# A change to a kernel

A Trainium2 kernel in raw Bass. Each change is traced through the code before it is run; then its result is given, and at the end why.

## The inputs

From the reference program:

~~~python
D_MODEL = 1024
BATCH = 1
SEQ = 256
DEPTH = 1
GRID_W = 64
CTX_LEN = 256
N_HEADS = 4
D_KEY = D_MODEL // 2
D_VAL = D_MODEL
HEAD_K = D_KEY // N_HEADS
HEAD_V = D_VAL // N_HEADS
DECAY_RANK = 16
DECAY_TAU = 16.0
CHUNK = 64
D_CONV = D_MODEL
CONV_W = 3
D_FF = ((-(-8 * D_MODEL // 3)) + 255) // 256 * 256
EPS = 1e-6
IN_SPLITS = (D_KEY, D_KEY, D_VAL, D_VAL, 2 * DECAY_RANK, D_CONV, D_CONV, D_CONV, D_MODEL, D_MODEL)
N_IN = sum(IN_SPLITS)
Q_BLOCK = 128
D_FF_2 = 2816
FFN_RES_WEIGHT = 0.5
ADA_SUBLAYERS = 3
ADA_WIDTH = ADA_SUBLAYERS * 3 * D_MODEL
MLA_HEADS = 8
MLA_Q_RANK = 256
MLA_KV_RANK = 128
MLA_NOPE = 64
MLA_ROPE = 32
MLA_V = 64
ROPE_THETA = 10000.0
CA_HEADS = 8
CA_HEAD_DIM = 64
CA_LEFT_CHUNKS = 8
CA_BAND = CA_LEFT_CHUNKS + 1
MAX_REL_DIST = 256
CA_WIDTH = CA_HEADS * CA_HEAD_DIM
MLA_OUT_WIDTH = MLA_HEADS * MLA_V
W_IN_COLS = MLA_Q_RANK + MLA_KV_RANK + MLA_ROPE + 3 * CA_WIDTH + 2 * D_MODEL
NEG_INF = -1e30
_drawn_inputs = setup_inputs
def setup_inputs(seed=0):
    out = dict(first_inputs(seed))
    for name, value in second_inputs(seed + 1).items():
        if name != "x":
            out[name + "_2"] = value
    return out
def setup_inputs(seed=0):
    import zlib
    import numpy as np
    out = dict(_drawn_inputs(seed))
    spreads = {}
    factors = {'ctx': 2.909,
     'c_ctx': 4.092,
     'b_ada': 4.261,
     'g_mix': 6.292,
     'w_dec_up': 3.168,
     'b_dec': 38.377,
     'g_head': 64.0,
     'g_ffn': 29.118,
     'g_final': 2.794,
     'mla_q_norm_2': 8.0,
     'mla_kv_norm_2': 3.252,
     'rel_bias_2': 4.617,
     'ffn2_norm_2': 3.999}
    for name, (base, spread) in spreads.items():
        noise = np.random.default_rng([zlib.crc32(name.encode()), seed]).standard_normal(out[name].shape)
        drawn = base * np.exp(spread * noise) if base else spread * noise
        out[name] = __import__('jax').numpy.asarray(drawn.astype(out[name].dtype))
    for name, factor in factors.items():
        out[name] = (out[name] * factor).astype(out[name].dtype)
    return out
~~~

## The kernel

This version passes the check below. Parts that the changes do not touch are left out, as marked.

~~~python
import math
from contextlib import ExitStack
import concourse.bass as bass
from concourse import mybir
F32 = mybir.dt.float32
F32R = mybir.dt.float32r
U32 = mybir.dt.uint32
I32 = mybir.dt.int32
ALU = mybir.AluOpType
ACT = mybir.ActivationFunctionType
AX = mybir.AxisListType
P = 128
D = 1024
# ... lines 14 to 17 left out
H1, HK, HV = 4, 128, 256
RANK = 16
CH = 64
NC = T // CH
# ... lines 22 to 46 left out
U_K, U_V, U_Q, U_CB = (P1.index((s, 0)) for s in ("k", "v", "q", "cb"))
TOKEN_MAJOR = ("v", "g", "mix_out", "ql", "kl", "cv", "out2")
def unit_banks(base, plan):
    banks, held, before = [], {}, []
    for n, (kind, m) in enumerate(plan):
        if n == 0:
            b = [0]
        elif kind in DUAL:
            b = [4, 7] if n % 2 == 0 else [5, 6]
        elif kind in ("uq", "ukv"):
            b = [0, 1, 2, 3]
        elif kind in ("bra", "brb"):
# ... lines 59 to 82 left out
for _kind in ("mla", "ca"):
    JOBS += [(_kind, 0, (0, 2, 4, 6)), (_kind, 0, (1, 3, 5, 7))]
    JOBS += [(_kind, 1, hs) for hs in ((0, 2), (1, 3), (4, 6), (5, 7))]
NJ = len(JOBS)
ADA = []
for _blk, _col in ((0, 2), (0, 3), (0, 4), (0, 5),
                   (1, 0), (1, 1), (1, 2), (1, 3), (1, 4),
                   (1, 5), (1, 6), (1, 7),
                   (1, 8)):
    ADA += [(_blk, _col * D + 256 * n) for n in range(4)]
NADA1, NADAF, NADA2 = 16, 10, 12
ADA_P2 = NADA1 + 2 * NADAF
ADA_LAST = ADA_P2 + NADA2
MOD_STEP = {4: 0, 5: 1, 7: 2, 9: 3, 11: 4, 13: 5, 16: 6, 18: 7, 21: 8, 24: 9, 26: 10, 28: 11, 30: 12, 32: 13, 34: 14, 36: 15}
ADA_FFN = [n for n in range(len(ADA)) if NADA1 <= n < ADA_P2 or n >= ADA_LAST]
ADA_MIX = [n for n in range(len(ADA)) if n not in ADA_FFN]
LAST_STEPS = (0, NF - 4, NF - 3, NF - 2)
def ada_pos(n):
    return n if n < NADA1 else n - NADA1 if n < ADA_P2 else n - ADA_P2
GATE_UNITS = [0, 12, 24, 36, 48]
NORM_UNITS = {2: (4, 8), 3: (16, 20), 4: (28, 32), 5: (40, 44)}
# ... lines 104 to 109 stand in the diff
def build(nc, a, out):
    with ExitStack() as ctx:
        def sb(name, shape, dt=F32):
            return ctx.enter_context(nc.sbuf_tensor(name, shape, dt))
        def sem(name):
            return ctx.enter_context(nc.semaphore(name))
        X = sb("X", [P, TT, D])
        raw = [sb(f"raw{i}", [P, KD * UC]) for i in range(RING)]
        whi = [sb(f"whi{i}", [P, KD * UC], F32R) for i in range(RING)]
        wlo = [sb(f"wlo{i}", [P, KD * UC], F32R) for i in range(RING)]
        ada_raw = sb("ada_raw", [P, KD, UC])
        A_both = sb("A_both", [P, KD, 2, T], F32R)
        A_hi, A_lo = A_both[:, :, 0, :], A_both[:, :, 1, :]
        B_hi = sb("B_hi", [P, KD, T], F32R)
        B_lo = sb("B_lo", [P, KD, T], F32R)
        KB = 256
        arena = sb("arena", [P, 87 * KB])
        ones = sb("ones", [P, P])
        twin = [ctx.enter_context(nc.psum_tensor(f"twin{i}", [P, 2, 512], F32)) for i in range(4)]
        bank = [twin[i // 2][:, i % 2, :] for i in range(8)]
        def at(kb, words):
            return arena[:, int(kb * KB):int(kb * KB) + words]
        def at3(kb, *shape):
            n = math.prod(shape)
            v = at(kb, n)
# ... lines 135 to 139 left out
        ident = at(85, P)
# ... lines 141 to 164 left out
        acc = at(0, 20 * UC)
        GR = at(20, D)
        ada0 = [at3(8 * j, KD, UC) for j in range(8)]
        ctxX = at3(64, TT, D)
        craw = at3(81, 3, KD)
        vrows = at(82, P)
        brows = at(82.5, P)
        dd_out = at(20, P)
        ada_flat = ada_raw[:, :, :].rearrange("p k n -> p (k n)")
        ada_half = ada_flat.rearrange("p (k n) -> p k n", k=4)
        c_wide = ada_flat[:, 0:KD * 32].rearrange("p (k s) -> p k s", k=KD)
        start_rows = [ada_flat[:, 256 + P * q:384 + P * q] for q in range(4)]
        dd_w = ada_flat[:, 768:768 + KD * P].rearrange("p (k w) -> p k w", k=KD)
        v_l = at3(24, TT, D)
        on = v_l
        v_c = at3(32, TT, D)
        sigb = at3(32, KD, T)
        qT1 = at3(40, H1, T)
        kT1 = at3(44, H1, T)
        siga = at3(40, KD, T)
        kTc = at3(48, H1, T)
        Eb = [at(52 + 2 * g, 512) for g in range(4)]
        Lb = [at(60 + 2 * g, 512) for g in range(4)]
        Qb = [at(12 + 2 * g, 512) for g in range(4)]
# ... lines 189 to 195 stand in the diff
        ones256 = at(74, 256)
        causal = [at(75, P), at(75.5, P)]
        ghb = at(76, HV)
        wdec = at3(77, 2, 512)
        T0, T1 = at(81, 512), at(83, 512)
        yT = X[:, :, :].rearrange("p t d -> p (t d)").rearrange("p (k t) -> p k t", k=KD)
        Xf = X[:, :, :].rearrange("p t d -> p (t d)")
        cbS = [Xf[:, 0:512], at(77, 512)]
        ccS = [Xf[:, 512:1024], at(79, 512)]
        uS, yS = Xf[:, 1024:1536], Xf[:, 1536:2048]
        finrow = [at(52, D), at(56, D)]
        start_h = [[at(8 * q + 2 * s, 512).rearrange("p (k t) -> p k t", k=2) for q in range(4)] for s in range(2)]
        XN = at3(24, TT, D)
        HF = at3(32, KD, T)
        sum_rows = HF[:, KD - 2:KD, :].rearrange("p k t -> p (k t)")
        sF = at(40, 512)
        hF = at(42, 512)
        yF = [at(44 + 2 * n, 512) for n in range(4)]
        aF, bF = at(60, 512), at(62, 512)
        xg = at3(44, TT, D)
        qf = at3(24, TT, H2, QH)
# ... lines 217 to 221 left out
        Pb = [at(40, 512), at(42, 512)]
# ... lines 223 to 227 left out
        Ur = at(64, 2048)
# ... lines 229 to 306 left out
        kt_sb = sem("kt_sb")
        s0_mm = sem("s0_mm")
        s0_ready = sem("s0_ready")
        kv_mm = sem("kv_mm")
        v_add = sem("v_add")
        s_scaled = sem("s_scaled")
        qm_done = sem("qm_done")
        sc_mm = sem("sc_mm")
        sc_ready = sem("sc_ready")
        ox_mm = sem("ox_mm")
# ... lines 317 to 388 left out
        def ada_landing(n):
            if n in ADA_FFN:
                return ada_landed, 16 * (ADA_FFN.index(n) + 1)
            return ada_landed_p, 16 * (ADA_MIX.index(n) + 1)
# ... lines 393 to 403 left out
        def cview(w, c0, n=UC):
            return w.rearrange("(k p) n -> p k n", p=P)[:, :, c0:c0 + n]
        def unit_source(kind, n):
# ... lines 407 to 413 left out
            if kind in first:
                w, c0 = first[kind]
                width = P if kind == "dd" else UC
                return cview(w, c0 + UC * n, width), KD, width
# ... lines 418 to 425 left out
        def ada_source(n):
            if ADA_P2 <= n < ADA_LAST:
                blk, c0 = ADA[n - n % 2]
                k = 4 * (n % 2)
                return a["w_ada_2"][0].rearrange("(p k) n -> p k n", k=KD)[:, k:k + 4, c0:c0 + 2 * UC]
            blk, c0 = ADA[n]
            w = a["w_ada"][0] if blk == 0 else a["w_ada_2"][0]
            return w.rearrange("(p k) n -> p k n", k=KD)[:, :, c0:c0 + UC]
# ... lines 434 to 436 left out
        def _(sp):
# ... lines 438 to 446 left out
            def load_ffn(f):
# ... lines 448 to 455 left out
                def piece(a, i, b, n):
                    if isinstance(i, tuple):
                        return bass.ds(lin(a, i, b), n)
                    return slice(a * i + b, a * i + b + n)
                def step(i, m):
# ... lines 461 to 463 left out
                    if f < 2:
                        n0 = NADA1 + NADAF * f
                        blk, c0 = ADA[n0 + m]
# ... lines 467 to 471 left out
                        sp.dma_start(ada_raw[:], w[:, :, piece(UC, i, c0 - UC * m, UC)]).then_inc(ada_landed, 16)
                    elif m in LAST_STEPS and i == m:
                        load_ada(ADA_LAST + LAST_STEPS.index(m))
# ... lines 475 to 488 left out
            for name, r0 in VEC.items():
# ... lines 490 to 492 left out
                sp.dma_start(vrows[r0:r0 + n, :], src).then_inc(vec_in, 16)
            for name, r0, n in (("b_ada", 0, 48), ("b_ada_2", 48, 72)):
                src = bass.AP(tensor=a[name].tensor, offset=0, ap=[[P, n], [1, P]])
                sp.dma_start(brows[r0:r0 + n, :], src).then_inc(vec_in, 16)
# ... lines 497 to 537 left out
        def norm_bank(n, b):
            return {0: (1, 2, 1, 2), 1: (4, 7, 4, 7), 2: (5, 6, 7, 2), 5: (4, 6, 7, 2)}.get(n, (4, 5, 6, 2))[b]
        def column_bank(n):
            return 7 if n in (3, 4) else 3
        def gate_bank(r):
            return {0: 6, 3: 2}.get(r, 4)
        def h_count(n, k):
            return 4 + 4 * (n - 2) + 2 * (k // 4) + k % 2 + 1
        def norm_count(n, k):
            return 8 + 8 * (n - 2) + k + 1
        def low_count(n):
            return 8 * n
        def head_group(n2, half):
            return {6: half, 7: 2 + half, 8: 4 + half, 9: 6 + half}.get(n2)
        def score_bank(j):
            return 3 if j % 2 and j < NJ - 2 else 6
        def job_slot(n2, half):
            return 2 * (n2 - 10) + half if 10 <= n2 < 18 else None
        def gla_pass(g):
            d, p = divmod(g, 2)
            return d, p, [c if d == 0 else NC - 1 - c for c in range(NC)]
# ... lines 559 to 567 stand in the diff
            return v.rearrange("p (t c) -> p t c", t=2)
        def decay_part(g, s, h):
            o = T * (g % 2) + P * h
            return twin[s][:, :, o:o + P]
        def pair3(v):
            return v.rearrange("p (h t) -> p h t", h=2)
        @block.gpsimd
        def _(pool):
            n_chain = [0]
            def link(ins):
                n_chain[0] += 1
                ins.then_inc(pool_chain, 1)
                pool.wait_ge(pool_chain, n_chain[0])
            def root(dst, src, width):
                link(nc.gpsimd.tensor_scalar(dst, src, 1.0 / width, EPS, ALU.mult, ALU.add))
                return nc.gpsimd.tensor_tensor(dst, dst, mhalf[:, 0:dst.shape[1]], ALU.pow)
            def gate_bias(r):
                blk, c0 = ADA[GATE_UNITS[r]]
                b = a["b_ada"] if blk == 0 else a["b_ada_2"]
                pool.dma_start(GR, b[0, c0:c0 + D].partition_broadcast(P)).then_inc(gr_in, 16)
            def negative_root(dst, src):
# ... lines 589 to 594 left out
            def split_norm(n):
                pool.wait_ge(part_done, 1 if n == 2 else 2)
                p0 = PARTIAL[n]
                part = ss[:, p0:p0 + TT]
                link(nc.gpsimd.tensor_scalar(part, part, EPS, None, ALU.add))
                for t in range(TT):
                    c = 2 * n + t
                    pool.wait_ge(sq_done, (4 if n == 2 else 6) + t + 1)
                    part = ss[:, p0 + t:p0 + t + 1]
                    link(nc.gpsimd.tensor_tensor(part, part, ss[:, c:c + 1], ALU.add))
                    negative_root(rstd[:, c:c + 1], part).then_inc(rstd_done, 1)
            def piece_norm(f, c0, done):
                for t in range(TT):
# ... lines 608 to 612 left out
                    negative_root(rstd[:, c0 + t:c0 + t + 1], p[0]).then_inc(done, 1)
# ... lines 614 to 655 left out
            link(nc.gpsimd.affine_select(out=causal[0][:, CH:P], in_=causal[0][:, CH:P], compare_op=ALU.is_ge,
                                         fill=0.0, base=-CH, pattern=[[0, CH]], channel_multiplier=1))
            link(nc.gpsimd.affine_select(out=causal[1][:, 0:CH], in_=causal[1][:, 0:CH], compare_op=ALU.is_ge,
                                         fill=0.0, base=CH - 1, pattern=[[0, CH]], channel_multiplier=-1))
            nc.gpsimd.memset(msk64.rearrange("p (c j) -> p c j", j=CH)[:, :, 0:1], 0.0).then_inc(consts, 1)
            pool.dma_start(ghb, a["g_head"][0].partition_broadcast(P)).then_inc(gh_in, 16)
            for i in range(4):
                for d in range(2):
                    r0 = 2 * RANK * i + RANK * d
                    pool.dma_start(wdec[r0:r0 + RANK, d, :], a["w_dec_up"][0, d]).then_inc(dec_in, 16)
# ... lines 666 to 669 left out
            for t in range(TT):
                pool.wait_ge(osq_done, t + 1)
                root(orstd[:, 4 * t:4 * t + 4], oss[:, 4 * t:4 * t + 4], HV).then_inc(orstd_done, 1)
# ... lines 673 to 685 left out
            nc.gpsimd.memset(U[0:CH, :, T - CH:T], NEG).then_inc(u_turned, 1)
# ... lines 687 to 702 left out
        def _(act):
            n_chain = [0]
            def link(ins):
                n_chain[0] += 1
                ins.then_inc(act_chain, 1)
                act.wait_ge(act_chain, n_chain[0])
# ... lines 709 to 734 left out
            def piece_squares(f):
                for t in range(TT):
                    for x in range(2):
                        j, cs = 2 * t + x, slice(512 * x, 512 * x + 512)
# ... lines 739 to 741 left out
                        if f == 0:
                            act.wait_ge(xg_piece, j + 1)
                            run(at(32 + 2 * j, 512), xg[:, t, cs], ACT.Square, scale=float(D) ** -0.5,
# ... lines 745 to 763 left out
            def start_quarter(q):
                h, ks = start_h[1][q], slice(2 * q, 2 * q + 2)
# ... lines 766 to 779 left out
            def evac1(u):
# ... lines 781 to 784 left out
                two = slice(2 * n, 2 * n + 2)
# ... lines 786 to 788 left out
                elif kind == "k":
                    run(kT1[:, two, :], b3[0])
                    run(kTc[:, two, :], b3[1]).then_inc(act_evac, 1)
                elif kind == "v":
                    run(v_l[:, :, UC * n:UC * n + UC], b3[0])
                    run(v_c[:, :, UC * n:UC * n + UC], b3[1]).then_inc(act_evac, 1)
                elif kind == "q":
                    run(qT1[:, two, :], b3[0], scale=float(HK) ** -0.5).then_inc(act_evac, 1)
                elif kind in ("cb", "cc"):
# ... lines 798 to 800 left out
                elif kind == "conv_out":
                    run(yT[:, two, :], b3[0]).then_inc(act_evac, 1)
                elif kind == "g":
# ... lines 804 to 806 left out
                elif kind in ("ga", "gb"):
# ... lines 808 to 812 left out
                elif kind == "gla_out":
                    act.wait_ge(mg_done, n + 1)
                    run(A_hi[:, two, :], (T0, T1)[n % 2].rearrange("p (m t) -> p m t", m=2)).then_inc(mghi_done, 1)
            def conv_tap(n):
                act.wait_ge(dve_evac, EV1[P1.index(("ch", n))][1])
# ... lines 818 to 821 left out
            def log_decays(g0):
                act.wait_ge(zd_mm, 2 * g0 + 4)
                for s in range(2):
                    for g in (g0, g0 + 1):
                        d, p, order = gla_pass(g)
                        E = pair3(Eb[g] if s == 0 else Lb[g])
# ... lines 828 to 831 left out
            def soft_part(g):
                act.wait_ge(z_abs, 2 * g + 4)
                for v in (Eb[g], Lb[g], Eb[g + 1], Lb[g + 1]):
                    ins = run(v, v, ACT.Exp, scale=-1.0)
                link(ins)
                for v in (Eb[g], Lb[g], Eb[g + 1], Lb[g + 1]):
                    run(v, v, ACT.Ln, bias=1.0).then_inc(z_log, 1)
            def decays(g):
                d = g // 2
                act.wait_ge(scan_done, g + 1)
                R, E = pair3(Mc[g % 2]), pair3(Eb[g])
                lo, hi = slice(0, T - 1), slice(1, T)
# ... lines 844 to 848 left out
                run(Lb[g], Ml[g % 2], ACT.Exp, scale=-1.0 / 16).then_inc(eq_done, 1)
            def key_tokens(g):
                act.wait_ge(kt_tr, g + 1)
                run(k_tok[g].rearrange("p a b c -> p (a b c)"), bank[g][:]).then_inc(kt_sb, 1)
            def ctx_key_tokens(g):
                act.wait_ge(ktc_tr, g + 1)
                run(Eb[g], bank[g][:]).then_inc(ktc_sb, 1)
            def scale_state(g, n):
                d, p, order = gla_pass(g)
                c = order[n + 1]
                S = state(g, n + 1)
                act.wait_ge(v_add, kv_order(g, n))
                for h in range(2):
                    v = S[:, HV * h:HV * h + HV]
                    ins = run(v, v, scale=alpha[:, g, h, c:c + 1])
                ins.then_inc(s_scaled, 1)
            def gla_front(u):
                if u == U_K:
                    log_decays(0)
                    soft_part(0)
                if u == U_K + 1:
                    decays(0)
                    decays(1)
                    evac1(U_K + 1)
                    log_decays(2)
                    soft_part(2)
                if u == U_V:
                    evac1(U_V)
                    decays(2)
                    decays(3)
                if u == U_V + 3:
                    for g in range(4):
                        ctx_key_tokens(g)
                if u == U_Q:
# ... lines 883 to 894 stand in the diff
                    for h in range(H1):
                        j = 4 * t + h
                        ins = run(at(52, 2048)[:, HV * j:HV * j + HV],
                                  bank[2 * t + h // 2][:, HV * (h % 2):HV * (h % 2) + HV], ACT.Square,
                                  accum_out=oss[:, j:j + 1])
                    ins.then_inc(osq_done, 1)
            def ffn(f):
                u0, n0 = BASE_FFN[f], NF * f
                def cross_part(i, u, b, o, done):
                    act.wait_ge(unit_used, lin(3, i, u))
                    run(pair3(o), twin[b // 2][:, :, T:2 * T]).then_inc(done, 1)
                def silu(i, u, b):
                    cross_part(i, u, b, aF, first_copy)
                    act.wait_ge(first_sum, lin(1, i, n0 + 1))
                    run(sF, sF, ACT.Silu).then_inc(silu_done, 1)
                    cross_part(i, u + 1, b + 2, bF, second_copy)
                def high(i, m):
                    act.wait_ge(prod_done, lin(1, i, n0 + 1))
                    run(hidden_part(B_hi, m), hF).then_inc(fhi_done, 1)
                def step(i, m):
# ... lines 915 to 926 left out
            def second():
# ... lines 928 to 931 left out
                def evac2(n2):
# ... lines 933 to 935 left out
                    two = slice(2 * n, 2 * n + 2)
# ... lines 937 to 971 left out
                for n2 in range(N2):
# ... lines 973 to 1014 left out
                    if P2[n2] in (("bra", 0), ("bra", 1)):
                        v = (siga2, sigb2)[P2[n2][1]]
                        act.wait_ge(act_evac, EV2[n2 - 1][1] if n2 == P2.index(("bra", 0)) else EV2[n2 - 2][1])
# ... lines 1018 to 1078 left out
        def _(pe):
            def mm(o, l, r, start, stop, **kw):
                return nc.tensor.matmul(o, l, r, start=start, stop=stop, **kw)
            def three(o, w, x, stat_w, first, last, **kw):
                (wh, wl), (xh, xl) = w, x
                for j, (p, q) in enumerate(((wh, xh), (wh, xl), (wl, xh))):
                    l, r = (p, q) if stat_w else (q, p)
                    ins = mm(o, l, r, first and j == 0, last and j == 2, **kw)
                return ins
            def step_product(u, o, x, half, token_major, k, start, w0=None, check=True):
# ... lines 1089 to 1091 left out
                ms = slice(P * half, P * half + P)
                if token_major:
                    w, xx = (wh[:, k, :], wl[:, k, :]), (x[0][:, k, ms], x[1][:, k, ms])
                else:
                    ws = ms if w0 is None else slice(w0, w0 + P)
                    w, xx = (wh[:, k, ws], wl[:, k, ws]), (x[0][:, k, :], x[1][:, k, :])
                return three(o, w, xx, not token_major, start, k == KD - 1, skip_group_check=not check)
# ... lines 1099 to 1112 left out
            def keep_warm(b, count):
                for _ in range(count):
                    mm(bank[b][:, 0:P], ones[:], ones[:], True, True)
# ... lines 1116 to 1135 left out
            def gate(r):
# ... lines 1137 to 1139 left out
                for x in range(2):
                    c = UC * ada_pos(g0) + 512 * x
                    ins = mm(bank[gate_bank(r) + x][:], ones[:], acc[:, c:c + 512], True, True)
                ins.then_inc(gr_mm, 1)
            def shift_and_scale(n, b):
                pe.wait_ge(*ada_done(NORM_UNITS[n][1] + 3))
                for j in range(4):
                    c = UC * ada_pos(NORM_UNITS[n][j // 2]) + 512 * (j % 2)
                    ins = mm(bank[b][32 * j:32 * j + 32, :], ones[:, 0:32], acc[:, c:c + 512], True, True)
# ... lines 1149 to 1158 left out
            def decay_products(g0):
# ... lines 1160 to 1165 left out
                for g in (g0, g0 + 1):
                    d, p, order = gla_pass(g)
                    for h in range(2):
                        for i in range(4):
                            r, c = slice(32 * i, 32 * i + 32), HK * (2 * p + h)
                            o = T * (g % 2) + P * h
                            ins = mm(bank[i][:, o:o + P], wdec[r, d, c:c + HK], dd_out[r, :], True, True)
                ins.then_inc(zd_mm, 4)
            def turn_keys(g, src, done):
                src = pair3(src)
                for t in range(TT):
                    for h in range(2):
                        c = P * (2 * t + h)
                        ins = nc.tensor.transpose(bank[g][:, c:c + P], src[:, h, P * t:P * t + P], ident)
                ins.then_inc(done, 1)
            def ctx_state(g):
                d, p, order = gla_pass(g)
                pe.wait_ge(ktc_sb, g + 1)
                if g >= 2:
                    pe.wait_ge(s0_ready, g - 1)
                for h in range(2):
                    c = HV * (2 * p + h)
                    for t in range(TT):
# ... lines 1189 to 1233 stand in the diff
                pe.wait_ge(s_scaled, kv_order(g, 2))
                for t in range(TT):
                    for h in range(2):
                        for c in (2 * t, 2 * t + 1):
                            S = state(g, order.index(c))
                            off = CH * (c % 2)
                            ins = mm(bank[2 * t + p][off:off + CH, HV * h:HV * h + HV],
                                     q3[:, h, CH * c:CH * c + CH], S[:, HV * h:HV * h + HV], False, True,
                                     skip_group_check=True)
                ins.then_inc(ox_mm, 1)
            def gla(u, half):
                if (u, half) == (U_K, 0):
                    decay_products(0)
                if (u, half) == (U_K + 1, 0):
                    decay_products(2)
                if (u, half) == (U_V + 3, 0):
                    pe.wait_ge(ek_done, 4)
                    for g in range(4):
                        turn_keys(g, Eb[g], ktc_tr)
                if (u, half) == (U_V + 3, 1):
                    for g in range(4):
                        pe.wait_ge(ktc_sb, g + 1)
                        turn_keys(g, Lb[g], kt_tr)
                slot = 2 * (u - U_Q) + half
                if slot in (0, 1):
# ... lines 1259 to 1286 stand in the diff
                    s = ring(u)
                    ws = slice(P * half, P * half + P)
                    wh = whi[s][:].rearrange("p (k w) -> p k w", k=KD)[:, k, ws]
                    wl = wlo[s][:].rearrange("p (k w) -> p k w", k=KD)[:, k, ws]
                    o = bank[b + half]
                    pair = A_both[:, k, :, :].rearrange("p s t -> p (s t)")
                    if k:
                        mm(o[:, 0:T], wl, A_hi[:, k, :], False, False, skip_group_check=True)
                        return mm(o[:], wh, pair, False, k == KD - 1, skip_group_check=True)
                    mm(o[:], wh, pair, True, False, skip_group_check=True)
                    return mm(o[:, 0:T], wl, A_hi[:, k, :], False, False, skip_group_check=True)
                def up(u, i, b):
                    pe.wait_ge(lo_ready, lin(3, i, u + 1))
                    for half in range(2):
                        for k in range(KD):
                            ins = up_step(u, b, half, k)
                    ins.then_inc(unit_used, 1)
                def first_up(u, b, before):
                    for k in range(KD):
                        pe.wait_ge(hlo_done, before + k + 1)
                        for half in range(2):
                            ins = up_step(u, b, half, k)
                    ins.then_inc(unit_used, 1)
                def down(u, i, m, first, last):
# ... lines 1311 to 1315 left out
                    for t in range(TT):
                        for x in range(2):
                            for k in range(2):
                                ts, cs = slice(P * t, P * t + P), slice(512 * x, 512 * x + 512)
                                kb = 2 * (m % 3) + k
                                ins = three(bank[2 * t + x][:], (wh[:, k, cs], wl[:, k, cs]),
                                            (B_hi[:, kb, ts], B_lo[:, kb, ts]), False,
                                            first and k == 0, last and k == 1, skip_group_check=True)
# ... lines 1324 to 1342 left out
            def second():
                def job(slot):
                    if slot < NJ:
# ... lines 1346 to 1349 left out
                        for x, h in enumerate(heads):
                            if kind == "mla":
                                l, r = qT2[0:QH, h, P * t:P * t + P], kT2[0:QH, h, 0:K]
                            else:
                                rows = slice(64 * (h % 2), 64 * (h % 2) + 64)
                                l, r = caq[rows, h // 2, P * t:P * t + P], cak[rows, h // 2, 0:K]
                            ins = mm(bank[score_bank(slot)][:, K * x:K * x + K], l, r, True, True)
# ... lines 1357 to 1365 left out
                    if 3 <= slot < NJ + 3:
# ... lines 1367 to 1371 left out
                        for x, h in enumerate(heads):
                            for kt in range(t + 1):
                                c = P * (x * (t + 1) + kt)
                                ins = mm(o[:, VD * h:VD * h + VD], pT[j % 2][:, c:c + P], v[:, kt, VD * h:VD * h + VD],
# ... lines 1376 to 1390 left out
                for n2, (kind, n) in enumerate(P2):
# ... lines 1392 to 1398 left out
                    if kind in ("uq", "ukv"):
# ... lines 1400 to 1403 left out
                        for t in range(TT):
                            ts = slice(P * t, P * t + P)
                            for x in range(2):
                                cs = slice(x * w // 2, (x + 1) * w // 2)
# ... lines 1408 to 1412 left out
                    elif kind in ("bra", "brb"):
# ... lines 1414 to 1418 left out
                        for m in range(4):
                            if m == 2 and n == 0 and not kk:
                                wait_banks(n2, BEFORE2[n2][1:], EV2)
                            for k in range(4):
                                if m == 0 and n == 0 and k % 2 == 0:
                                    pe.wait_ge(olo_done, 2 * kk + k // 2 + 1)
                                cs = slice(P * m, P * m + P)
# ... lines 1426 to 1432 left out
                    else:
# ... lines 1434 to 1437 left out
                        for half in range(2):
# ... lines 1439 to 1443 left out
                            elif (kind, n) == ("out2", 3):
# ... lines 1445 to 1452 left out
            def after_half(n2, half, job, out_group):
# ... lines 1454 to 1465 left out
                if g is not None:
                    if g < 4:
                        pe.wait_ge(rope_done, 1)
                    else:
                        pe.wait_ge(rope_done, 2)
                        pe.wait_ge(act_evac, EV2[P2.index(("ukv", 0))][1])
# ... lines 1472 to 1483 left out
                if slot is not None:
                    if slot == 0:
                        pe.wait_ge(qk_sb, 8)
                        pe.wait_ge(act_evac, EV2[P2.index(("ukv", 0))][1])
# ... lines 1488 to 1490 left out
            def start_modulation(q):
# ... lines 1492 to 1495 left out
                for k in range(KD):
                    for i in range(4):
                        x, m = divmod(i, 2)
                        ins = mm(bank[3][32 * i:32 * i + 32, 0:P], c_wide[:, k, :],
# ... lines 1500 to 1518 left out
            def decay_quarter(q):
# ... lines 1520 to 1524 left out
                for m in range(2):
                    k = 2 * q + m
                    for i in range(4):
                        x, th = 1 - i // 2, i % 2
                        ins = mm(bank[0][32 * i:32 * i + 32, 0:P], dd_w[:, k, 0:2 * RANK],
# ... lines 1530 to 1574 left out
            for u, (kind, n) in enumerate(P1):
# ... lines 1576 to 1587 left out
                for half in range(2):
# ... lines 1589 to 1595 left out
                    elif (kind, n) == ("mix_out", 3):
                        ins.then_inc(half_out, 1)
                    gla(u, half)
                if kind == "ga":
# ... lines 1600 to 1602 left out
                    for m in range(2):
                        for t in range(TT):
                            c = T * m + P * t
                            f0 = HV * n + P * m
# ... lines 1607 to 1617 left out
        def _(dve):
            n_chain = [0]
            def link(ins):
                n_chain[0] += 1
                ins.then_inc(dve_chain, 1)
                dve.wait_ge(dve_chain, n_chain[0])
            def tt(o, x, y, op):
                return nc.vector.tensor_tensor(o, x, y, op)
# ... lines 1626 to 1638 left out
            def split_part(u, part):
                dve.wait_ge(hi_ready, u + 1)
                cs = slice(0, 3 * UC) if part == 0 else slice(3 * UC, KD * UC)
                ins = rest(wlo[ring(u)][:, cs], raw[ring(u)][:, cs], whi[ring(u)][:, cs])
                if part:
# ... lines 1644 to 1692 left out
            def start_columns(q):
                k = slice(2 * q, 2 * q + 2)
                v = bank[3][:, T:T + P].rearrange("p (x k s) -> p x s k", x=2, k=2)[:, :, 0:2, :]
                both = [P, 2, 2]
# ... lines 1697 to 1701 left out
                tt(shift[:, :, k], v[:, 0], bcol[:, 2 * q:2 * q + 2].unsqueeze(1).to_broadcast(both), ALU.add)
                c = KD + 2 * q
                link(tt(scale[:, :, k], v[:, 1], bcol[:, c:c + 2].unsqueeze(1).to_broadcast(both), ALU.add))
                g = VEC["g_mix"] + 2 * q
                stt(scale[:, :, k], scale[:, :, k], 1.0, vec[:, g:g + 2].unsqueeze(1).to_broadcast(both),
                    ALU.add, ALU.mult).then_inc(start_mod, 1)
            def start_quarter(q):
                ks = slice(2 * q, 2 * q + 2)
# ... lines 1710 to 1744 left out
            def conv(n):
# ... lines 1746 to 1748 left out
                u4 = uS.rearrange("p (m r t) -> p m r t", m=2, t=CH)
                y4 = yS.rearrange("p (m r t) -> p m r t", m=2, t=CH)
                dve.wait_ge(tap_done, n + 1)
                for m in range(2):
                    y = y4[:, m, :, 1:CH]
                    ins = stt(y, u4[:, m, :, 0:CH - 1], tap(0, m), y, ALU.mult, ALU.add)
                link(ins)
                for m in range(2):
                    y = y4[:, m, :, 0:CH - 1]
                    ins = stt(y, u4[:, m, :, 1:CH], tap(2, m), y, ALU.mult, ALU.add)
# ... lines 1759 to 1764 left out
            def evac1(u):
                kind, n = P1[u]
                b = BANKS1[u]
                two = slice(2 * n, 2 * n + 2)
# ... lines 1769 to 1775 left out
                elif kind == "g":
# ... lines 1777 to 1783 left out
                    o = on[:, :, HV * n:HV * n + HV]
                    tt(o, o, T1.rearrange("p (t d) -> p t d", t=TT), ALU.mult).then_inc(gt_done, 1)
                elif kind == "ga":
# ... lines 1787 to 1789 left out
                elif kind == "gb":
                    dve.wait_ge(act_evac, EV1[u][1])
                    tt(yT[:, two, :], yT[:, two, :], sigb[:, two, :], ALU.mult).then_inc(yb_done, 1)
                elif kind == "gla_out":
# ... lines 1794 to 1802 left out
                elif kind == "mix_out" and n < 3:
                    residual(u, n, b[0], EV1[u][1], Xr)
                elif kind == "mix_out":
                    last_residual(u, b[0], Xr)
            def residual(u, n, b, count, old):
                T = (T0, T1)[n % 2].rearrange("p (t d) -> p t d", t=TT)
                cs = slice(UC * n, UC * n + UC)
# ... lines 1810 to 1818 left out
            def last_residual(u, b, old):
                n = 3
                T3 = T1.rearrange("p (t d) -> p t d", t=TT)
                cs = slice(UC * n, UC * n + UC)
# ... lines 1823 to 1835 left out
            def log_decays(g0):
                for s in range(2):
                    dve.wait_ge(z_abs, 2 * g0 + 2 * s + 2)
                    for g in (g0, g0 + 1):
                        d, p, order = gla_pass(g)
# ... lines 1841 to 1848 left out
            def sums(g):
                d = g // 2
                M, E = Mc[g % 2], Eb[g]
# ... lines 1852 to 1865 left out
                M, L = Ml[g % 2], Lb[g]
# ... lines 1867 to 1874 left out
                B3, D3 = (v.rearrange("p (c j) -> p c j", j=CH) for v in (L, M))
                link(tt(D3, B3, B3[:, :, mid:mid + 1].to_broadcast([P, 8, CH]), ALU.subtract))
                B4, D4 = (v.rearrange("p (h c j) -> p h c j", h=2, j=CH) for v in (L, M))
                first, at_, of = (0, slice(1, 4), slice(0, 3)) if d == 0 else (3, slice(0, 3), slice(1, 4))
                nc.vector.tensor_copy(alpha[:, g, :, first:first + 1], B4[:, :, first, mid:mid + 1])
                tt(alpha[:, g, :, at_], D4[:, :, of, last], B4[:, :, at_, mid], ALU.add).then_inc(d_done, 1)
            def decayed_keys(g):
                d, p = divmod(g, 2)
                dve.wait_ge(act_evac, EV1[U_K + p][1])
                dve.wait_ge(ex_done, g + 1)
                kc3, EX = kTc[:, 2 * p:2 * p + 2, :], pair3(Eb[g])
                lo, edge = (slice(0, T - 1), slice(T - 1, T)) if d == 0 else (slice(1, T), slice(0, 1))
                tt(EX[:, :, lo], EX[:, :, lo], kc3[:, :, lo], ALU.mult)
                nc.vector.tensor_copy(EX[:, :, edge], kc3[:, :, edge])
                dve.wait_ge(eq_done, g + 1)
                tt(pair3(Lb[g]), pair3(Lb[g]), kT1[:, 2 * p:2 * p + 2, :], ALU.mult).then_inc(ek_done, 1)
            def decayed_queries(p):
                dve.wait_ge(act_evac, EV1[U_Q + p][1])
                for g in (p, 2 + p):
                    tt(pair3(Qb[g]), pair3(Qb[g]), qT1[:, 2 * p:2 * p + 2, :], ALU.mult).then_inc(qm_done, 1)
            def first_state(g):
                d, p, order = gla_pass(g)
                c = order[0]
                dve.wait_ge(s0_mm, g + 1)
                for h in range(2):
                    hs = slice(HV * h, HV * h + HV)
# ... lines 1901 to 1924 stand in the diff
                    sums(0)
                    sums(1)
                if u == U_K + 1:
                    log_decays(2)
                    sums(2)
                    split(U_V + 2)
                    sums(3)
                if u == U_V:
                    for g in range(4):
                        decayed_keys(g)
            def gla_step(slot):
# ... lines 1936 to 1951 stand in the diff
                dve.wait_ge(gh_in, 16)
                for t in range(TT):
                    dve.wait_ge(orstd_done, t + 1)
                    for h in range(H1):
                        stt(on[:, t, HV * h:HV * h + HV], bank[2 * t + h // 2][:, HV * (h % 2):HV * (h % 2) + HV],
                            orstd[:, 4 * t + h:4 * t + h + 1], ghb, ALU.mult, ALU.mult).then_inc(on_done, 1)
            def ffn(f):
                u0, n0 = BASE_FFN[f], NF * f
                def product(i, b):
                    dve.wait_ge(first_copy, lin(1, i, n0 + 1))
                    if i != 0 or n0:
                        dve.wait_ge(prod_done, lin(1, i, n0))
                    tt(pair3(sF), pair3(aF), twin[b // 2][:, :, 0:T], ALU.add).then_inc(first_sum, 1)
                    dve.wait_ge(second_copy, lin(1, i, n0 + 1))
                    if i != 0 or n0:
                        dve.wait_ge(flo_done, lin(1, i, n0))
                    tt(pair3(hF), pair3(bF), twin[b // 2 + 1][:, :, 0:T], ALU.add).then_inc(second_sum, 1)
                    dve.wait_ge(second_sum, lin(1, i, n0 + 1))
                    dve.wait_ge(silu_done, lin(1, i, n0 + 1))
                    tt(hF, sF, hF, ALU.mult).then_inc(prod_done, 1)
# ... lines 1972 to 1974 left out
                def step(i, m):
# ... lines 1976 to 1986 left out
                    elif m in LAST_STEPS and i == m:
                        n1 = ADA_LAST + LAST_STEPS.index(m)
# ... lines 1989 to 2001 left out
                for t in range(TT):
                    for x in range(2):
                        j, cs = 2 * t + x, slice(512 * x, 512 * x + 512)
# ... lines 2005 to 2027 left out
            def bias_col(n):
                blk, c0 = ADA[NORM_UNITS[n][0]]
                return (0 if blk == 0 else 48) + c0 // P
            def second():
# ... lines 2032 to 2040 left out
                for part in TURN:
                    link(stt(ang, nrd, -part, ang, ALU.mult, ALU.add))
# ... lines 2043 to 2045 left out
                def evac2(n2):
# ... lines 2047 to 2061 left out
                    if kind == "brb":
                        def merged_low(x):
                            k = slice(4 * n + 2 * x, 4 * n + 2 * x + 2)
# ... lines 2065 to 2067 left out
                        for x in range(2):
# ... lines 2069 to 2072 left out
                            k = slice(4 * n + 2 * x, 4 * n + 2 * x + 2)
# ... lines 2074 to 2089 left out
                    elif kind == "out2":
# ... lines 2091 to 2110 left out
                def job(j):
# ... lines 2112 to 2125 left out
                    if kind == "mla":
                        link(nc.vector.memset(s3[0:CH, :, K - CH:K], -NEG))
# ... lines 2128 to 2138 left out
                def merge_low(kk, m):
                    k = slice(4 * kk + 2 * m, 4 * kk + 2 * m + 2)
# ... lines 2141 to 2143 left out
                for n2 in range(N2):
# ... lines 2145 to 2175 left out
                    if n2 in ADA2_STEP:
                        adapt_half(ADA_P2 + ADA2_STEP.index(n2))
# ... lines 2178 to 2264 left out
~~~

## The check

Each version is built for the chip and then run in the instruction-level simulator with its race detector on. The run must end, and the outputs must be finite and agree with the reference within bounds. A version can fail by a data race, a semaphore race, a deadlock, NaN or inf, wrong values, a read of memory that it has not written, or a refusal by the build. The simulator fills memory that was never written with NaN and refuses most reads of bytes that still belong to an earlier tile.

## Change 1, to the kernel above

~~~diff
--- before.py
+++ after.py
@@ -104,6 +104,8 @@
 VEC = {"g_mix": 0, "g_ffn": 8, "ffn1_norm_2": 16, "mix_norm_2": 24, "ffn2_norm_2": 32,
        "b_dec": 40, "w_conv": 48, "mla_q_norm_2": 72, "mla_kv_norm_2": 74}
 NVEC = 75
+KV_STEPS = [(0, 0), (1, 0), (0, 1), (1, 1), (0, 2), (1, 2), (2, 0), (3, 0), (2, 1), (3, 1), (2, 2), (3, 2)]
+KV_SLOTS = {2: (0, 2), 3: (2, 4), 4: (4, 8), 5: (8, 10), 6: (10, 12)}
 PARTIAL = {2: 0, 5: 2}
 BROWS = 48 + 72
 ADA2_STEP = [1, 3, 5, 7, 9, 11, 12, 13, 14, 15, 16, 17]
@@ -189,7 +191,7 @@
         k_tokc = [at3(52 + 2 * g, TT, 2, P) for g in range(4)]
         k_tok = [at3(kb, TT, 2, P) for kb in (48, 50, 44, 46)]
         scT = [at3(68 + 2 * x, TT, 2, P) for x in range(2)]
-        later_S = [[at(kb, 512) for kb in kbs] for kbs in ((32, 34, 36), (38, 8, 10))]
+        later_S = [[at(kb, 512) for kb in kbs] for kbs in ((32, 34, 36), (38, 8, 10), (81, 83, 72), (40, 42, 20))]
         Mc, Ml = [at(81, 512), at(68, 512)], [at(83, 512), at(70, 512)]
         Xr = at3(52, TT, D)
         msk64 = at(72, 512)
@@ -559,9 +561,16 @@
         def middle_and_last(d):
             return (CH // 2 - 1, CH - 1) if d == 0 else (CH // 2, 0)
         def state(g, n):
-            return Eb[g] if n == 0 else later_S[g % 2][n - 1]
+            return Eb[g] if n == 0 else later_S[g][n - 1]
         def kv_order(g, n):
-            return 6 * (g // 2) + 2 * n + g % 2 + 1
+            return KV_STEPS.index((g, n)) + 1
+        def kv_bank(g, n):
+            if g < 2:
+                return 6 + g if n == 2 else 2 * g + n
+            return (2 * (g - 2), 2 * (g - 2) + 1, 4 + g)[n]
+        def kv_made(g, n):
+            rounds = 0 if g < 2 and n < 2 else 1 if (n == 2) == (g < 2) else 2
+            return 4 * rounds + 2 * (g % 2) + 2
         def q_order(g):
             return 2 * (g % 2) + g // 2 + 1
         def token_halves(v):
@@ -883,12 +892,9 @@
                     for g in range(4):
                         key_tokens(g)
             def gla_step(slot):
-                if slot in (2, 3, 4):
-                    scale_state(0, slot - 2)
-                    scale_state(1, slot - 2)
-                if slot in (9, 10, 11):
-                    scale_state(2, slot - 9)
-                    scale_state(3, slot - 9)
+                if slot in KV_SLOTS:
+                    for j in range(*KV_SLOTS[slot]):
+                        scale_state(*KV_STEPS[j])
             def head_squares():
                 act.wait_ge(ox_mm, 4)
                 for t in range(TT):
@@ -1189,45 +1195,40 @@
                         ins = mm(bank[6 + g % 2][:, HV * h:HV * h + HV], k_tokc[g][:, t, h, :], v_c[:, t, c:c + HV],
                                  t == 0, t == TT - 1)
                 ins.then_inc(s0_mm, 1)
-            def chunk_state(g, n):
-                d, p, order = gla_pass(g)
-                c = order[n]
-                t, off = c // 2, CH * (c % 2)
-                rows = slice(off, off + CH)
-                pe.wait_ge(kt_sb, g + 1)
-                if n:
-                    pe.wait_ge(v_add, kv_order(g, n - 1))
-                elif g < 2:
-                    pe.wait_ge(s0_ready, g + 3)
-                else:
-                    pe.wait_ge(sc_ready, g - 1)
-                for h in range(2):
-                    v0 = HV * (2 * p + h)
-                    ins = mm(bank[6 + g % 2][:, HV * h:HV * h + HV], k_tok[g][rows, t, h, :],
-                             v_l[rows, t, v0:v0 + HV], True, True)
-                ins.then_inc(kv_mm, 1)
+            def chunk_states(*blocks):
+                pe.wait_ge(kt_sb, 4)
+                for p in range(2):
+                    for h in range(2):
+                        for d, n in blocks:
+                            g = 2 * d + p
+                            c = gla_pass(g)[2][n]
+                            t, off = c // 2, CH * (c % 2)
+                            rows = slice(off, off + CH)
+                            v0 = HV * (2 * p + h)
+                            ins = mm(bank[kv_bank(g, n)][:, HV * h:HV * h + HV], k_tok[g][rows, t, h, :],
+                                     v_l[rows, t, v0:v0 + HV], True, True)
+                    ins.then_inc(kv_mm, 2)
             def scores(g):
                 d, p, order = gla_pass(g)
                 q3, k3 = pair3(Qb[g]), pair3(Lb[g])
                 pe.wait_ge(qm_done, q_order(g))
-                pe.wait_ge(v_add, kv_order(g, 2))
+                pe.wait_ge(v_add, (7, 9, 8, 10)[g])
                 for h in range(2):
                     for c in range(NC):
                         for x in range(2):
                             js = CH * c + CH // 2 * x
                             i0, ni = (CH * c, CH) if x == d else (js, CH // 2)
                             r0, c0 = js % P, P * (2 * (c // 2) + h) + i0 % P
-                            ins = mm(bank[6 + g % 2][r0:r0 + CH // 2, c0:c0 + ni], k3[:, h, js:js + CH // 2],
+                            ins = mm(bank[g][r0:r0 + CH // 2, c0:c0 + ni], k3[:, h, js:js + CH // 2],
                                      q3[:, h, i0:i0 + ni], True, True)
                 ins.then_inc(sc_mm, 1)
-            def inside_chunks(g):
-                d, p, order = gla_pass(g)
-                pe.wait_ge(sc_ready, g + 1)
+            def inside_chunks(p):
+                pe.wait_ge(sc_ready, 4)
                 for t in range(TT):
                     for h in range(2):
                         c = HV * (2 * p + h)
-                        mm(bank[2 * t + p][:, HV * h:HV * h + HV], scT[g % 2][:, t, h, :], v_l[:, t, c:c + HV],
-                           d == 0 and h == 0, False, skip_group_check=True)
+                        mm(bank[2 * t + p][:, HV * h:HV * h + HV], scT[p][:, t, h, :], v_l[:, t, c:c + HV],
+                           h == 0, False, skip_group_check=True)
             def between_chunks(g):
                 d, p, order = gla_pass(g)
                 q3 = pair3(Qb[g])
@@ -1259,28 +1260,26 @@
                     pe.wait_ge(act_evac, EV1[U_Q - 1][1])
                     ctx_state(2 * slot)
                     ctx_state(2 * slot + 1)
-                if slot in (2, 3, 4):
-                    chunk_state(0, slot - 2)
-                    chunk_state(1, slot - 2)
+                if slot == 2:
+                    chunk_states((0, 0), (0, 1))
+                if slot == 4:
+                    pe.wait_ge(s0_ready, 4)
+                    pe.wait_ge(v_add, kv_order(1, 0))
+                    chunk_states((0, 2), (1, 0))
                 if slot == 5:
-                    scores(0)
-                    scores(1)
+                    pe.wait_ge(v_add, kv_order(1, 2))
+                    chunk_states((1, 1), (1, 2))
                 if slot == 6:
+                    for g in range(4):
+                        scores(g)
+                if slot == 9:
                     inside_chunks(0)
                     inside_chunks(1)
-                if slot in (7, 8):
-                    between_chunks(slot - 7)
-                if slot in (9, 10, 11):
-                    chunk_state(2, slot - 9)
-                    chunk_state(3, slot - 9)
-                if slot == 12:
-                    scores(2)
-                    scores(3)
-                if slot == 13:
-                    inside_chunks(2)
-                    inside_chunks(3)
-                if slot in (14, 15):
-                    between_chunks(slot - 12)
+                    between_chunks(0)
+                    between_chunks(1)
+                if slot == 10:
+                    between_chunks(2)
+                    between_chunks(3)
             def ffn(f):
                 u0, n0 = BASE_FFN[f], NF * f
                 def up_step(u, b, half, k):
@@ -1901,24 +1900,27 @@
                     ins = ts(Eb[g][:, hs], bank[6 + g % 2][:, hs], alpha[:, g, h, c:c + 1], None, ALU.mult)
                 ins.then_inc(s0_ready, 1)
             def add_state(g, n):
-                dve.wait_ge(kv_mm, kv_order(g, n))
+                dve.wait_ge(kv_mm, kv_made(g, n))
                 if n == 0:
                     dve.wait_ge(s0_ready, g + 1)
-                    if g >= 2:
-                        dve.wait_ge(ox_mm, g - 1)
                 else:
                     dve.wait_ge(s_scaled, kv_order(g, n - 1))
-                tt(state(g, n + 1), state(g, n), bank[6 + g % 2][:], ALU.add).then_inc(v_add, 1)
+                tt(state(g, n + 1), state(g, n), bank[kv_bank(g, n)][:], ALU.add).then_inc(v_add, 1)
             def mask_scores(g):
-                d = g // 2
-                v = scT[g % 2].rearrange("p a b c -> p (a b) c")
+                d, p = divmod(g, 2)
+                both = scT[p].rearrange("p a b c -> p (a b c)")
+                part = both if d == 0 else Lb[p]
                 m = causal[d].bitcast(U32).unsqueeze(1).to_broadcast([P, 4, P])
-                if g >= 2:
-                    dve.wait_ge(ox_mm, g - 1)
-                link(nc.vector.memset(scT[g % 2].rearrange("p a b c -> p (a b c)"), 0.0))
+                if d:
+                    dve.wait_ge(sc_mm, p + 1)
+                link(nc.vector.memset(part, 0.0))
                 dve.wait_ge(sc_mm, g + 1)
-                nc.vector.copy_predicated(v, m, bank[6 + g % 2][:].rearrange("p (a c) -> p a c", a=4))\
-                    .then_inc(sc_ready, 1)
+                ins = nc.vector.copy_predicated(part.rearrange("p (a c) -> p a c", a=4), m,
+                                                bank[g][:].rearrange("p (a c) -> p a c", a=4))
+                if d:
+                    link(ins)
+                    ins = tt(both, both, part, ALU.add)
+                ins.then_inc(sc_ready, 1)
             def gla_front(u):
                 if u == U_K:
                     log_decays(0)
@@ -1936,16 +1938,13 @@
                 if slot in (0, 1):
                     first_state(2 * slot)
                     first_state(2 * slot + 1)
-                if slot in (2, 3, 4):
-                    add_state(0, slot - 2)
-                    add_state(1, slot - 2)
-                if slot == 5:
+                if slot in KV_SLOTS:
+                    for j in range(*KV_SLOTS[slot]):
+                        add_state(*KV_STEPS[j])
+                if slot == 6:
                     mask_scores(0)
                     mask_scores(1)
-                if slot in (9, 10, 11):
-                    add_state(2, slot - 9)
-                    add_state(3, slot - 9)
-                if slot == 12:
+                if slot == 7:
                     mask_scores(2)
                     mask_scores(3)
             def norm_heads():
~~~

### Trace

1. Hunks in order.
- `KV_STEPS` and `KV_SLOTS`: new order of the twelve (g, n) steps over slots 2 to 6.
- `later_S`: four rows. g=2 gets 81, 83, 72 KB (`T0`/`Mc[0]`, `T1`/`Ml[0]`, `msk64`); g=3 gets 40, 42 (`qT1`) and 20 (`GR`, `dd_out`).
- `state`, `kv_order`, `kv_bank`, `kv_made`: new indices, banks 0 to 3, 6, 7, thresholds on `kv_mm`.
- ACT `gla_step`: `scale_state` in `KV_STEPS` order.
- PE `chunk_states`: two blocks per call, `kv_mm` += 2 per p; the old waits on `v_add`, `s0_ready`, `sc_ready` go.
- `scores` writes `bank[g]`; `inside_chunks(p)` runs once per p behind `sc_ready` 4.
- PE schedule: slots 2, 4, 5, 6, 9, 10.
- DVE `add_state` loses its `ox_mm` wait; `mask_scores` stages d=1 in `Lb[p]` and adds into `scT[p]`.
- DVE schedule: masks at slots 6 and 7.

2. Counts. `kv_order`: (0,0)=1, (1,0)=2, (0,1)=3, (1,1)=4, (0,2)=5, (1,2)=6, (2,0)=7, (3,0)=8, (2,1)=9, (3,1)=10, (2,2)=11, (3,2)=12. DVE and ACT both walk this list, so `v_add` and `s_scaled` follow it. PE raises `kv_mm` to 2, 4 in slot 2, then 6, 8 in slot 4, then 10, 12 in slot 5. `kv_made`: (0,0), (0,1) give 2; (1,0), (1,1) give 4; (0,2), (2,0) give 6; (1,2), (3,0) give 8; (2,1), (2,2) give 10; (3,1), (3,2) give 12. Each equals the increment of the p-group holding that product.

3. Banks. Slot 2 writes (0,0) to 0, (0,1) to 1, (1,0) to 2, (1,1) to 3. Their last readers are `key_tokens`, covered by `pe.wait_ge(kt_sb, 4)`. Slot 4 writes (0,2) to 6, (2,0) to 0, (1,2) to 7, (3,0) to 2. Banks 6 and 7 were read by `first_state`, covered by `s0_ready` 4; banks 0 and 2 by steps 1 and 2, covered by `v_add` 2. Slot 5 writes (2,1) to 1, (2,2) to 6, (3,1) to 3, (3,2) to 7, last read at steps 3, 5, 4, 6, all under `v_add` 6. `scores` overwrites banks 0, 1, 2, 3, last read at steps 7, 9, 8, 10, which is the tuple `(7, 9, 8, 10)`. `inside_chunks` writes banks 0 to 3 after `sc_ready` 4. Whether the units' own products use these banks lies in `unit_banks`, which is partly left out.

4. Row tiles in one bank? Each call alternates 64-row blocks. `order` is [0,1,2,3] for d=0 and [3,2,1,0] for d=1. Slot 2: c=0 (rows 0 to 63) and c=1 (rows 64 to 127). Slot 4: c=2 (off 0) and c=3 (off 64). Slot 5: c=2 (off 0) and c=1 (off 64). The Trainium skill, page "PSUM — Partial Sum Buffer", says different row tiles must not write one bank at once. Within a call the two blocks go to different banks: 0/1, 2/3; 6/0, 7/2; 1/6, 3/7. Across calls, bank 0 changes row tile between slots 2 and 4, with `v_add` 2 between. Each product has start and stop true, so the second `h` clears bits only.

5. Cycle of waits? PE slot 4 needs `v_add` 2, from DVE slot 2, which needs `kv_mm` 4 from PE slot 2. PE slot 5 needs `v_add` 6 from DVE slot 4: step 5 needs `kv_mm` 6 and `s_scaled` 3, and ACT slot 3 gives that after `v_add` 3. Step 9 needs `kv_mm` 10 and `s_scaled` 7 (ACT slot 4, after `v_add` 7). PE slot 6 needs `v_add` 10 from DVE slot 5. `between_chunks` needs `s_scaled` up to 12 from ACT slot 6. Every printed wait points to the same or an earlier slot. `qm_done` 4 is now needed at PE slot 6; the call of `decayed_queries` is left out.

6. New state bytes at 40 KB. `add_state(3, 0)` writes `at(40, 512)`, which is `qT1[:, 0:2, :]`; `add_state(3, 1)` writes `at(42, 512)`, which is `qT1[:, 2:4, :]`. Writers: ACT `run(qT1[:, two, :], b3[0], ...)` for units `U_Q` and `U_Q + 1`. Readers: DVE `decayed_queries(0)` and `(1)`, each incrementing `qm_done`. Unit `U_Q + 1` ends at PE slot 3; the state writes come in DVE slots 4 and 5. Is the DVE read ordered before the DVE write? The waits in front of step 8 are `kv_mm` 8 and `s0_ready` 4. Behind `kv_mm` 8 stand PE's `kt_sb`, `s0_ready` and `v_add` 2 waits. `qm_done` is first waited in `scores`, in slot 6, after both writes. A `v_add` increment covers an earlier read only if DVE completes in order. The Trainium skill, page "VectorE: DVE Perf Modes", warns that consecutive DVE ops are unsafe for read-after-write; for write-after-read the Trainium skill does not say. Several DVE instructions with semaphore waits (steps 5 to 7) stand between, provided `decayed_queries(0)` precedes slot 4. The printed lines show no fault, but the placement is unseen.

7. Bytes at 81, 83, 72, 20. `Mc[0]`, `Ml[0]` were last read by ACT `decays(2)`; `ex_done` and `eq_done` reach DVE in `decayed_keys`, which closes those reads. `msk64` serves `sums`, followed by `d_done`, `decays`, and the same waits. `at(72, 512)` ends at 74, short of `ones256`. `dd_out` was read by `decay_products`, ordered through `zd_mm` and the decays chain. Later writers (`T0`/`T1` in the g units, `gate_bias` into `GR`) sit behind left-out waits. `between_chunks` now ends at slot 10 instead of 15, so the states die earlier than before.

8. Removed `ox_mm` waits. They guarded shared `later_S[g % 2]` and `scT[g % 2]`. Each g now owns its states, and `scT[p]` is complete before its single reader. Both hazards vanish with the sharing.

9. `mask_scores`. For d=1 the memset writes `Lb[p]`, which `scores(p)` read as `k3`; `dve.wait_ge(sc_mm, p + 1)` closes it. `turn_keys` read it earlier, under `kt_tr` and `kt_sb`. `link(ins)` orders the predicated copy before the add. The add reads `both`, written by `mask_scores(p)` in slot 6, whose copy only increments `sc_ready`; DVE never waits on it. For p=1: copy of g=1, then the linked memset of g=2, its linked copy and add, the linked memset and copy of g=3, then the read. DVE waits on `dve_chain` for later instructions before reading, and the page cited in step 6 states that one intervening DVE op removes the stale read. Closed by `link(nc.vector.memset(part, 0.0))`. Both inputs start at partition 0, and the copy has one PSUM input.

10. Values. The sum of the two masked score tiles times `v_l` equals the two former products. `inside_chunks(p)` starts at h=0, clearing the bank's bits; h=1 overwrites on clear bits; `between_chunks` accumulates g=0 to 3 and raises `ox_mm` to 4 as `head_squares` expects. Unwritten score quarters are excluded by the masks as before, onto zeroed `part`.

11. Weighing. Every bank hand-over has a matching count, and no printed wait forms a cycle. The possible faults, none certain, are the `qT1` reuse of step 6, same-engine ordering in step 9, and unseen unit banks. The riskiest access fully visible is `scores` overwriting banks 0 to 3, closed by `pe.wait_ge(v_add, (7, 9, 8, 10)[g])`. The version is forecast to pass, with a data race the likeliest alternative.

Verdict before the run: it passes the check (chance of passing: 60 in 100).

### Result

The version failed with a data race.

~~~text
PsumBankConflict: PSUM bank conflict (core 0): DVE READ(twin0) and the earlier PE WRITE(twin0) both use PSUM bank 1, partitions 0-31, and nothing orders them: the earlier instruction is PE instruction #1017 and engine DVE is only synchronized with PE instructions through #990.
Prior Instruction I-3280 :  PE Matmult out=[dt.float32@twin0_set+768:[[1024, 128], [1, 256]]] in=[dt.float32@arena_set+7424:[[22272, 64], [1, 256]], dt.float32@arena_set+11648:[[22272, 64], [1, 128]]] start_tensor_calc=True stop_tensor_calc=True tile_size=(64, 128) tile_position=(0, 0) 
Current Instruction I-8990 : DVE TensorTensor wait:S[s_scaled]>=7 out=[dt.float32@arena_set+21248:[[22272, 128], [1, 512]]] in=[dt.float32@arena_set+20736:[[22272, 128], [1, 512]], dt.float32@twin0_set+512:[[1024, 128], [1, 512]]] op=AluOpType.add  update:S[v_add]++1
~~~

## Trying a fix

DVE instruction I-8990 waits for `s_scaled` 7, writes arena word 21248 (83 KB) and reads 20736 (81 KB) and twin0+512: it is `add_state(2, 1)` on bank 1. The PE write I-3280 at twin0+768 is the h=1 product of the same step, made in slot 5, PE #1017; DVE is synchronized only through #990. In `kv_made(2, 1)`, `(n == 2) == (g < 2)` compares False with False, so `rounds` is 1 and the wait is `kv_mm` 6, a slot 4 count. Slot 5 raises 10. `(3, 1)` likewise gets 8 instead of 12. The new `kv_made` line set this off. Only `(2, 0)` and `(3, 0)` belong to round 1 among g >= 2. Mending the helper cures both steps; moving products would disturb the bank plan.

~~~diff
--- before.py
+++ after.py
@@ -570,5 +570,5 @@
             return (2 * (g - 2), 2 * (g - 2) + 1, 4 + g)[n]
         def kv_made(g, n):
-            rounds = 0 if g < 2 and n < 2 else 1 if (n == 2) == (g < 2) else 2
+            rounds = 0 if g < 2 and n < 2 else 1 if g < 2 or n == 0 else 2
             return 4 * rounds + 2 * (g % 2) + 2
         def q_order(g):
~~~

The helper now gives 10 for `(2, 1)` and `(2, 2)`, 12 for `(3, 1)` and `(3, 2)`, and leaves the other eight unchanged. PE slot 5 supplies 10 and 12 after waiting only for `v_add` 6, which DVE slot 4 gives, so no cycle arises. `scores` inherits proper completion of steps 9 and 10. The remaining risk is reuse of 81, 83, 20 and 40 KB against left-out accesses, which the first race may have hidden. Chance of passing: 84 in 100.

The patched version passed the check.

The run confirms that the new `kv_made` clears the race and that no further fault shows; no chip ran it. It cures the fault: the two raised thresholds are the counts of the producing products, and no part of the change is given up. One word of the forecast is false: "after waiting only for `v_add` 6", since `chunk_states` also has `pe.wait_ge(kt_sb, 4)`.

## Why change 1 failed

Where nothing but a semaphore count orders a read of a bank after the write, the count that the consumer waits for must be one that the producer reaches only after that write. Before the change each product raised `kv_mm` by 1 and DVE waited for its own `kv_order(g, n)`.

A chip can be harmed, depending on timing. An early read adds the stale (0,1) or (1,1) product. By the PSUM page cited in step 4, overlapping access by two engines to one bank and quadrant also raises `PSUM_COLLISION` and gives wrong reads.

The trace in hindsight. Step 2 went wrong: "(2,1), (2,2) give 10; (3,1), (3,2) give 12". It listed the values that the PE schedule requires and did not put (2,1) and (3,1) through the expression. Its sentence "Each equals the increment of the p-group holding that product" is false for the same two steps. The other ten values were right, and so were the `kv_mm` totals per slot, so the mismatch lay in printed lines.

The error carried on. Step 5 said "Step 9 needs `kv_mm` 10"; in the failing version it waited for less. Step 11 said "Every bank hand-over has a matching count"; this holds for the waits checked in step 3 before PE overwrites a bank, but fails for the PE-to-DVE hand-over of banks 1 and 3 in slot 5. The `qT1` reuse and the ordering in `mask_scores`, which step 11 suspected, stand unchanged in the patched version, and it passed; that settles nothing about the chip.

To carry over. When a change computes a semaphore threshold with a compact boolean expression, evaluate it literally for every index pair, the both-False cases included. Compare each value with the producer's count at the instruction that writes the bank being read.
